# A change to a kernel

A Trainium2 kernel in Tile for eight cores. Each change is traced through the code before it is run; then its result is given, and at the end why.

## The inputs

From the reference program:

~~~python
D_MODEL = 1024
BATCH = 1
SEQ = 256
DEPTH = 2
SSM_WIDTH = D_MODEL // 2
SSM_GROUP = 16
SSM_GROUPS = SSM_WIDTH // SSM_GROUP
SSM_STATE = 64
ATTN_WIDTH = D_MODEL - SSM_WIDTH
ATTN_HEAD_DIM = 64
ATTN_HEADS = ATTN_WIDTH // (2 * ATTN_HEAD_DIM)
IN_COLS = SSM_WIDTH + 3 * ATTN_WIDTH
D_FF = 2752
N_EXPERTS = 8
TOP_K = 2
D_FF_EXPERT = 3584
N_DENSE = (DEPTH + 1) // 2
N_MOE = DEPTH // 2
Q_BLOCK = 128
NORM_EPS = 1e-6
STEP_MIN = 1e-3
STEP_MAX = 1e-1
kernel_name = "hymba_style_s5_diffattn_moe_encoder"
~~~

The reference program's inputs, by name, type and shape, before any split over the cores:

~~~text
x: bfloat16 [1, 256, 1024]
g_mix: bfloat16 [2, 1024]
w_in: bfloat16 [2, 1024, 2048]
ssm_lambda_re: bfloat16 [2, 2, 32, 64]
ssm_lambda_im: bfloat16 [2, 2, 32, 64]
ssm_log_step: bfloat16 [2, 2, 32]
ssm_b_re: bfloat16 [2, 2, 32, 64, 16]
ssm_b_im: bfloat16 [2, 2, 32, 64, 16]
ssm_c_re: bfloat16 [2, 2, 32, 16, 64]
ssm_c_im: bfloat16 [2, 2, 32, 16, 64]
ssm_d: bfloat16 [2, 512]
w_glu: bfloat16 [2, 512, 512]
b_glu: bfloat16 [2, 512]
g_ssm_out: bfloat16 [2, 512]
lambda_q1: bfloat16 [2, 64]
lambda_k1: bfloat16 [2, 64]
lambda_q2: bfloat16 [2, 64]
lambda_k2: bfloat16 [2, 64]
g_subln: bfloat16 [2, 128]
w_out: bfloat16 [2, 1024, 1024]
g_ffn: bfloat16 [2, 1024]
dense_w_gate: bfloat16 [1, 1024, 2752]
dense_w_up: bfloat16 [1, 1024, 2752]
dense_w_down: bfloat16 [1, 2752, 1024]
w_router: bfloat16 [1, 1024, 8]
b_router: bfloat16 [1, 8]
moe_w_gate: bfloat16 [1, 8, 1024, 3584]
moe_w_up: bfloat16 [1, 8, 1024, 3584]
moe_w_down: bfloat16 [1, 8, 3584, 1024]
g_final: bfloat16 [1024]
~~~

## The kernel

This version passes the check below. Parts that the changes do not touch are left out, as marked.

~~~python
import contextlib
import math
import concourse.bass as bass
from concourse import mybir
BF = mybir.dt.bfloat16
F32 = mybir.dt.float32
F16 = mybir.dt.float16
I32 = mybir.dt.int32
ALU = mybir.AluOpType
ACTF = mybir.ActivationFunctionType
AX = mybir.AxisListType
MESH = ("core_a", "core_b", "hbm")
RG = [list(range(8))]
EPS = 1e-6
NA, NB, NC_, ND = 2, 6, 2, 5
NP = NA + NB + NC_ + ND
DBG = False
DBGN = []
def input_shard_spec():
    return {
        "ssm_lambda_re": (None, None, MESH, None),
        "ssm_lambda_im": (None, None, MESH, None),
        "ssm_log_step": (None, None, MESH),
        "ssm_b_re": (None, None, MESH, None, None),
        "ssm_b_im": (None, None, MESH, None, None),
        "ssm_c_re": (None, None, MESH, None, None),
        "ssm_c_im": (None, None, MESH, None, None),
        "ssm_d": (None, MESH),
# ... lines 29 to 37 stand in the diff
    out = outs[0]
    V, S, G, T = nc.vector, nc.scalar, nc.gpsimd, nc.tensor
    pid = nc.partition_id()
    DBGN.clear()
    def dump(name, ap, shape, dt):
        if DBG:
            d = nc.dram_tensor("dbg_" + name, shape, dt)
            nc.sync.dma_start(out=d[tuple(slice(None) for _ in shape)], in_=ap)
            DBGN.append("dbg_" + name)
    st = contextlib.ExitStack()
    with st:
        cst = st.enter_context(tc.sbuf_pool(name="cst", bufs=1, side="left"))
        act = st.enter_context(tc.sbuf_pool(name="act", bufs=1, side="left"))
        act2 = act
        rga = st.enter_context(tc.sbuf_pool(name="rga", bufs=1, side="right"))
        wk = st.enter_context(tc.sbuf_pool(name="wk", bufs=2, side="left"))
        pps = st.enter_context(tc.psum_pool(name="pps", bufs=4))
        lst = st.enter_context(contextlib.ExitStack())
        ssm = lst.enter_context(tc.sbuf_pool(name="ssm", bufs=1, side="left"))
        wp = lst.enter_context(tc.sbuf_pool(name="wp", bufs=1, side="left"))
        fst = lst.enter_context(contextlib.ExitStack())
        fp = fst.enter_context(tc.sbuf_pool(name="fp", bufs=1, side="left"))
        tst = st.enter_context(contextlib.ExitStack())
        tmp_p = tst.enter_context(tc.sbuf_pool(name="tmp", bufs=1, side="right"))
        def ps():
            return pps.tile([128, 512], F32, name="ps", bufs=3)
        def pm():
            return pps.tile([128, 512], F32, name="pm", bufs=1)
        def pa():
            return pps.tile([128, 512], F32, name="pa")
        SYNC = mybir.DependencyInfo(mybir.DependencyClass.Sync, mybir.DependencyReason.DATA)
        def after(inst, prev):
            if prev is not None:
                tc.add_manual_dep(inst.ins, prev.ins.name, SYNC)
        ld = nc.sync.dma_start
        lstep = tmp_p.tile([128, 16], BF, name="lstep")
        ld(out=lstep[:], in_=ins["ssm_log_step"].rearrange("i d g -> (i d g)").unsqueeze(0).to_broadcast([128, 16]))
        lam16 = tmp_p.tile([16, 2, 2, 64], BF, name="lam16")
        for j, nm in enumerate(("ssm_lambda_re", "ssm_lambda_im")):
            ld(out=lam16[:, j], in_=ins[nm].rearrange("i d g p -> (i d g) p").unsqueeze(1).to_broadcast([16, 2, 64]))
        cn = tmp_p.tile([128, 2, 2, 64], BF, name="cn")
        for j, nm in enumerate(("ssm_c_re", "ssm_c_im")):
            ld(out=cn[:, :, j, :], in_=ins[nm].rearrange("i d g h p -> (d g h) i p"))
        braw = tmp_p.tile([16, 2, 1024], BF, name="braw")
        ld(out=braw[:, 0], in_=ins["ssm_b_re"].rearrange("i d g p h -> (i d g) (p h)"))
        ld(out=braw[:, 1], in_=ins["ssm_b_im"].rearrange("i d g p h -> (i d g) (p h)"))
        x_sb = act.tile([128, 2, 1024], BF, name="x_sb", tag="sA")
        ld(out=x_sb[:], in_=ins["x"][0].rearrange("(a p) d -> p a d", p=128))
        rowt = tmp_p.tile([50, 128], BF, name="rowt")
        ld(out=rowt[0:16], in_=ins["g_mix"].rearrange("i (k p) -> (i k) p", p=128))
        ld(out=rowt[16:32], in_=ins["g_ffn"].rearrange("i (k p) -> (i k) p", p=128))
        ld(out=rowt[32:40], in_=ins["g_final"].rearrange("(k p) -> k p", p=128))
        ld(out=rowt[40:48], in_=ins["g_ssm_out"].rearrange("i (k p) -> (i k) p", p=128))
        ld(out=rowt[48:50], in_=ins["g_subln"][:, :])
        w_u, w_qkv = [], []
        def load_win(i):
            wu = wp.tile([128, 8, 64], BF, name=f"wu{i}", tag="wu")
            wq = wp.tile([128, 8, 3, 128], BF, name=f"wq{i}", tag="wq")
            w_u.append(wu)
            w_qkv.append(wq)
            wr = ins["w_in"][i].rearrange("(k p) c -> p k c", p=128)
            first = ld(out=wu[:], in_=wr[:, :, bass.ds(pid * 64, 64)])
            for s in range(3):
                ld(out=wq[:, :, s, :], in_=wr[:, :, bass.ds((pid // 2) * 128 + 512 * (s + 1), 128)])
# ... lines 102 to 104 left out
        ld(out=d16[:], in_=ins["ssm_d"].rearrange("i (g h) -> h i g", h=16))
        lqk = tmp_p.tile([1, 4, 2, 64], BF, name="lqk")
        for j, nm in enumerate(("lambda_q1", "lambda_k1", "lambda_q2", "lambda_k2")):
            ld(out=lqk[:, j], in_=ins[nm].rearrange("(o i) d -> o i d", o=1))
        xo = tmp_p.tile([32, 1024], BF, name="xo")
        ld(out=xo[:], in_=ins["x"][0][bass.ds(pid * 32, 32), :])
        bglu = cst.tile([1, 2, 512], BF, name="bglu")
        ld(out=bglu[:], in_=ins["b_glu"].rearrange("(o i) c -> o i c", o=1))
        w_glu, w_out = [], []
        def load_wo(i, gate=None):
            w_glu.append(wp.tile([128, 4, 512], BF, name="wglu", tag="wglu"))
            w_out.append(wp.tile([128, 8, 1024], BF, name="wo", tag="wo"))
            after(ld(out=w_glu[i][:], in_=ins["w_glu"][i].rearrange("(r p) c -> p r c", p=128)), gate)
            after(ld(out=w_out[i][:, 4:8], in_=ins["w_out"][i][512:1024, :].rearrange("(r p) c -> p r c", p=128)), gate)
            after(ld(out=w_out[i][:, 0:4], in_=ins["w_out"][i][0:512, :].rearrange("(r p) c -> p r c", p=128)), gate)
        load_wo(0)
        FT = [(0, 128), (128, 128), (256, 88)]
        wfg = fp.tile([128, 8, 344], BF, name="wfg")
        wfu = fp.tile([128, 8, 344], BF, name="wfu")
        wfd = fp.tile([128, 3, 1024], BF, name="wfd")
        ld(out=wfg[:], in_=ins["dense_w_gate"][0].rearrange("(k p) c -> p k c", p=128))
        ld(out=wfu[:], in_=ins["dense_w_up"][0].rearrange("(k p) c -> p k c", p=128))
        ld(out=wfd[:, 0:2, :], in_=ins["dense_w_down"][0][0:256, :].rearrange("(k p) c -> p k c", p=128))
        ld(out=wfd[0:88, 2, :], in_=ins["dense_w_down"][0][256:344, :])
        brt = cst.tile([1, 8], BF, name="brt")
        ld(out=brt[:], in_=ins["b_router"][:, :])
# ... lines 131 to 147 stand in the diff
                wtiles.append(wload(pool, len(wtiles), f"{tag}{j}", gate))
        prefetch(rga, 0, NA, "ra")
        class InOrder:
            def __init__(self, eng):
                self.eng = eng
            def __getattr__(self, nm):
                fn = getattr(self.eng, nm)
                def call(*a, **k):
                    return tc.keep_in_program_order(fn(*a, **k))
                return call
        V, S, T, G = InOrder(nc.vector), InOrder(nc.scalar), InOrder(nc.tensor), InOrder(nc.gpsimd)
        iof = cst.tile([128, 256], F32, name="iof")
        G.iota(iof[:], [[1, 256]], base=0, channel_multiplier=0, allow_small_or_imprecise_dtypes=True)
        iop = cst.tile([128, 1], F32, name="iop")
        G.iota(iop[:], [[0, 1]], base=0, channel_multiplier=1, allow_small_or_imprecise_dtypes=True)
        NK = 50
        kv = tmp_p.tile([128, 2, NK], F32, name="kv")
# ... lines 165 to 173 left out
        ones = cst.tile([128, 128], BF, name="ones")
        V.memset(ones[:], 1.0)
        pih = cst.tile([128, 1], F32, name="pih")
        V.memset(pih[:], 1.570796)
        nhalf = cst.tile([128, 2], F32, name="nhalf")
        V.memset(nhalf[:], -0.5)
        ident = cst.tile([128, 128], BF, name="ident")
        V.tensor_scalar(out=ident[:], in0=iof[:, 0:128], scalar1=iop[:], scalar2=None, op0=ALU.is_equal)
        sg = cst.tile([128, 1], F32, name="sg")
        V.tensor_scalar(out=sg[:], in0=iop[:], scalar1=63.5, scalar2=-2.0, op0=ALU.is_gt, op1=ALU.mult)
        V.tensor_scalar(out=sg[:], in0=sg[:], scalar1=1.0, scalar2=None, op0=ALU.add)
        swp = cst.tile([128, 256], BF, name="swp")
        V.tensor_copy(swp[:, 0:128], ident[:])
        V.tensor_copy(swp[:, 128:192], ident[:, 64:128])
        V.tensor_scalar(out=swp[:, 192:256], in0=ident[:, 0:64], scalar1=-1.0, scalar2=None, op0=ALU.mult)
        ssw = swp[:, 128:256]
        kv8 = tmp_p.tile([128, 8, NK], F32, name="kv8")
        for d in range(2):
            V.tensor_copy(kv8[:, d * 4 : d * 4 + 4], kv[:, d].unsqueeze(1).to_broadcast([128, 4, NK]))
        def pow1(dst, src, n, scale):
            m = wk.tile([128, 2], F32, name="pw_m")
            nc.gpsimd.tensor_scalar(out=m[:, 0:n], in0=src, scalar1=scale, scalar2=EPS, op0=ALU.mult, op1=ALU.add)
            nc.gpsimd.tensor_tensor(out=dst, in0=m[:, 0:n], in1=nhalf[:, 0:n], op=ALU.pow)
        def spin(n, dep=None, eng=None):
            p = pm()
            eng = eng or nc.tensor
            for j in range(n):
                after(eng.matmul(p[:], ident[:], swp[:, 0:256].unsqueeze(1).to_broadcast([128, 2, 256]), start=True, stop=True), dep if j == 0 else None)
        step = tmp_p.tile([128, 16], F32, name="step")
        S.activation(step[:], lstep[:], ACTF.Exp)
        p = ps()
        for j in range(2):
            T.matmul(p[:, j * 16 : j * 16 + 16], lam16[:, j].rearrange("q d p -> q (d p)"), ident[0:16, 0:16], start=True, stop=True)
        lm = tmp_p.tile([128, 2, 16], F32, name="lm")
        V.tensor_copy(lm[:], p[:, 0:32].rearrange("p (j q) -> p j q", j=2))
        at = tmp_p.tile([128, 2, 16], F32, name="at")
        V.tensor_tensor(out=at[:, 0], in0=lm[:, 0], in1=step[:], op=ALU.mult)
        V.scalar_tensor_tensor(out=at[:, 1], in0=lm[:, 1], scalar=1.0 / (2 * math.pi), in1=step[:], op0=ALU.mult, op1=ALU.mult)
        p_b = ps()
        bv = braw[:].rearrange("q c (p h) -> q h (c p)", h=16)
        for hh in range(16):
            T.matmul(p_b[:, hh * 16 : hh * 16 + 16], bv[:, hh], ident[0:16, 0:16], start=True, stop=True)
        p_c = ps()
        for i in range(2):
            T.matmul(p_c[:, i * 128 : i * 128 + 128], cn[:, i].rearrange("q a p -> q (a p)"), ident[:], start=True, stop=True)
# ... lines 219 to 225 left out
        def ssm_tables(i, V, S, G, between=None, gate=None):
# ... lines 227 to 229 left out
            after(V.tensor_tensor(out=kt[:], in0=kv8[:], in1=at[:, 1, q0 : q0 + 8].unsqueeze(2).to_broadcast([128, 8, NK]), op=ALU.mult), gate)
            ka = tmp_p.tile([128, 8, 18], F32, name="ka")
            after(V.tensor_tensor(out=ka[:], in0=kv8[:, :, 0:18], in1=at[:, 0, q0 : q0 + 8].unsqueeze(2).to_broadcast([128, 8, 18]), op=ALU.mult), gate)
            rho = tmp_p.tile([128, 8, 18], F32, name="rho")
            S.activation(rho[:], ka[:], ACTF.Exp)
            rnd = tmp_p.tile([128, 8, NK], F32, name="rnd")
            V.tensor_scalar(out=rnd[:], in0=kt[:], scalar1=MAGIC, scalar2=MAGIC, op0=ALU.add, op1=ALU.subtract)
            V.tensor_tensor(out=kt[:], in0=kt[:], in1=rnd[:], op=ALU.subtract)
            S.activation(sn[:], kt[:], ACTF.Sin, scale=TWO_PI)
            V.scalar_tensor_tensor(out=rnd[:], in0=kt[:], scalar=-1.0, in1=kt[:], op0=ALU.mult, op1=ALU.max)
            S.activation(co[:], rnd[:], ACTF.Sin, scale=-TWO_PI, bias=pih[:])
# ... lines 241 to 244 left out
            G.tensor_copy(RD[:, 0:4], rho[:, 0:4, 8:9].to_broadcast([128, 4, 32]))
            G.tensor_copy(RD[:, 4:8], rho[:, 4:8, 0:1].to_broadcast([128, 4, 32]))
# ... lines 247 to 277 left out
        for i in range(2):
            w1_m.append(ssm.tile([128, 8, 144], F16, name=f"w1_{i}"))
            w2_m.append(ssm.tile([128, 8, 128], F16, name=f"w2_{i}"))
            win_m.append(ssm.tile([128, 8, 256], F16, name=f"win_{i}"))
            mm_m.append(ssm.tile([128, 4, 128], F16, name=f"mm_{i}"))
        bc4 = lambda t, n: t.unsqueeze(2).to_broadcast([128, 8, n, 16])
        ac4 = lambda t, n: t.unsqueeze(3).to_broadcast([128, 8, n, 16])
        def ssm_build(i, V, G, S, gate=None):
# ... lines 286 to 320 left out
        def ssm_build2(i, parts, V, gate=None):
# ... lines 322 to 324 left out
            after(V.tensor_tensor(out=w1v, in0=u1[:], in1=u2[:], op=ALU.add), gate)
            t1 = tmp_p.tile([128, 8, 8, 16], F32, name="t1")
            t1i = V.tensor_tensor(out=t1[:], in0=ac4(LA[:, :, 9:17], 8), in1=bc4(Bb1[:], 8), op=ALU.mult)
            after(t1i, gate)
            wb = tmp_p.tile([128, 8, 128], F16, name="wb")
            mk["wb"] = V.tensor_tensor(out=wb[:].rearrange("p q (j h) -> p q j h", h=16), in0=t1[:], in1=t2[:], op=ALU.subtract)
            return wb
        def ssm_w2(i, T, S, gate=None):
            w1, w2 = w1_m[i], w2_m[i]
            for d in range(2):
                p = ps()
                o = 16 if d == 0 else 0
                after(T.matmul(p[:], ssw, w1[:, d * 4 : d * 4 + 4, o : o + 128], start=True, stop=True), gate if d == 0 else None)
                S.copy(w2[:, d * 4 : d * 4 + 4, :].rearrange("p q c -> p (q c)"), p[:])
        def ssm_win(i, wb, T, S, V, gate=None):
            win = win_m[i]
            for q in range(0, 8, 2):
                p = ps()
                for r in range(2):
                    after(T.matmul(p[:, r * 256 : r * 256 + 256], wb[:, q + r], swp[:], start=True, stop=True), gate)
                dst = win[:, q : q + 2, :].rearrange("p q c -> p (q c)")
                if q % 4:
                    V.tensor_copy(dst, p[:])
                else:
                    S.copy(dst, p[:])
        def ssm_local(i, T, V, gate=None):
            w1, mm = w1_m[i], mm_m[i]
            p = pm()
            for g in range(4):
                for l in range(8):
                    c0 = g * 128 + 112 - 16 * l
                    after(T.matmul(p[:, g * 128 + 16 * l : g * 128 + 128], bpad[i][:, c0 : c0 + 128], w1[:, g, 0 : 128 - 16 * l], start=(l == 0), stop=False), gate if l == 0 else None)
                for l in range(8):
                    c0 = (4 + g) * 128 + 112 - 16 * l
                    T.matmul(p[:, g * 128 : g * 128 + 16 * l + 16], bpad[i][:, c0 : c0 + 128], w1[:, 4 + g, 128 - 16 * l : 144], start=False, stop=(l == 7))
            for g in range(4):
                V.scalar_tensor_tensor(out=mm[:, g], in0=ident[:], scalar=dsk[:, i * 4 + g : i * 4 + g + 1], in1=p[:, g * 128 : g * 128 + 128], op0=ALU.mult, op1=ALU.add)
        rs0 = cst.tile([128, 2], F32, name="rs0")
        pow1(rs0[:], ss[:], 2, 1.0 / 1024)
        S.activation(xn[:, 0], x_sb[:, 0], ACTF.Copy, scale=rs0[:, 0:1])
        S.activation(xn[:, 1], x_sb[:, 1], ACTF.Copy, scale=rs0[:, 1:2])
        p = ps()
        T.matmul(p[:, 0:50], rowt[:], ident[0:50, 0:50], start=True, stop=True)
        gvt = cst.tile([128, 50], F32, name="gvt")
# ... lines 369 to 372 left out
        for k in range(8):
            p = pa()
            for a in range(2):
                T.matmul(p[:, a * 128 : a * 128 + 128], xn[:, a, k * 128 : k * 128 + 128], ident[:], start=True, stop=True)
            S.activation(hT[:, k], p[:, 0:256], ACTF.Copy, scale=gvf[:, 0, k : k + 1])
        p_d = ps()
        T.matmul(p_d[:, 0:8], d16r[:].rearrange("p l h -> p (l h)"), d16[:].rearrange("p i g -> p (i g)"), start=True, stop=True)
        dsk = cst.tile([128, 8], F32, name="dsk")
        V.tensor_copy(dsk[:], p_d[:, 0:8])
        bsel = cst.tile([64, 4, 240], BF, name="bsel")
        nc.gpsimd.memset(bsel[:], 0.0)
        nc.gpsimd.tensor_copy(bsel[:, :, 112:128], ident[0:64, 0:64].rearrange("p (g h) -> p g h", h=16))
        V, S, G = nc.vector, nc.scalar, nc.gpsimd
        with tc.issue_after(mk["wb"].ins):
            tab = tmp_p.tile([128, 3, 8], F32, name="tab")
            V.tensor_copy(tab[:, 2], iof[:, 0:8])
            for c in range(2):
                V.memset(tab[:, 0].rearrange("p (a b) -> p a b", b=2)[:, :, c], float(c))
            for c in range(4):
                V.memset(tab[:, 1, 2 * c : 2 * c + 2], -(2.0 ** (-2.0 * (c + 1))))
            cs = cst.tile([128, 3], F32, name="cs")
            V.tensor_copy(cs[:], tab[:, :, bass.ds(pid, 1)].rearrange("p a o -> p (a o)"))
            b1 = cs[:, 0:1]
            b0t = cst.tile([128, 1], F32, name="b0t")
            V.tensor_scalar(out=b0t[:], in0=b1, scalar1=-1.0, scalar2=1.0, op0=ALU.mult, op1=ALU.add)
            relf = tmp_p.tile([128, 256], F32, name="relf")
            tqp = cst.tile([128, 1], F32, name="tqp")
            V.scalar_tensor_tensor(out=tqp[:], in0=b1, scalar=128.0, in1=iop[:], op0=ALU.mult, op1=ALU.add)
            V.tensor_scalar(out=relf[:], in0=iof[:], scalar1=tqp[:], scalar2=None, op0=ALU.subtract)
            rel = cst.tile([128, 256], BF, name="rel")
            V.scalar_tensor_tensor(out=rel[:], in0=relf[:], scalar=-1.0, in1=relf[:], op0=ALU.mult, op1=ALU.max)
            nsl = cst.tile([128, 128], BF, name="nsl")
            V.tensor_scalar(out=nsl[:], in0=ident[:], scalar1=cs[:, 1:2], scalar2=None, op0=ALU.mult)
            fsel = cst.tile([128, 8, 176], BF, name="fsel")
            G.memset(fsel[:], 0.0)
            idl = ident[:].rearrange("p (l h) -> p l h", h=16)
            V.tensor_scalar(out=fsel[:, :, 48:64], in0=idl, scalar1=b0t[:], scalar2=None, op0=ALU.mult)
            V.tensor_scalar(out=fsel[:, :, 112:128], in0=idl, scalar1=b1, scalar2=None, op0=ALU.mult)
            gsof = cst.tile([128, 2, 4], F32, name="gsof")
            V.tensor_scalar(out=gsof[:].rearrange("p i r -> p (i r)"), in0=gvt[:, 40:48], scalar1=0.5, scalar2=None, op0=ALU.mult)
            gsm = cst.tile([128, 2, 2], F32, name="gsm")
            linit = [0.8 - 0.6 * math.exp(-0.3 * i) for i in range(2)]
            for i in range(2):
                V.tensor_scalar(out=gsm[:, i, 0:1], in0=gvt[:, 48 + i : 49 + i], scalar1=b0t[:], scalar2=1.0 - linit[i], op0=ALU.mult, op1=ALU.mult)
                V.tensor_scalar(out=gsm[:, i, 1:2], in0=gvt[:, 48 + i : 49 + i], scalar1=b1, scalar2=1.0 - linit[i], op0=ALU.mult, op1=ALU.mult)
            one1 = cst.tile([1, 128], F32, name="one1")
            G.memset(one1[:], 1.0)
            epsr = cst.tile([1, 32], F32, name="epsr")
            G.memset(epsr[:], EPS)
            ones_d = cst.tile([128, 128], BF, name="ones_d")
# ... lines 423 to 430 stand in the diff
        T = nc.tensor
        def rsq(dst, src, n):
            y = wk.tile([128, 32], F32, name="nt_y")[:, 0:n]
            t = wk.tile([128, 32], F32, name="nt_t")[:, 0:n]
            V.tensor_scalar(out=y.bitcast(I32), in0=src.bitcast(I32), scalar1=-0.5, scalar2=1597463007.0, op0=ALU.mult, op1=ALU.add)
            for it in range(2):
                V.tensor_tensor(out=t, in0=y, in1=y, op=ALU.mult)
                V.scalar_tensor_tensor(out=t, in0=t, scalar=-0.5, in1=src, op0=ALU.mult, op1=ALU.mult)
                V.scalar_tensor_tensor(out=dst if it else y, in0=t, scalar=1.5, in1=y, op0=ALU.add, op1=ALU.mult)
        nlam = cst.tile([128, 2], F32, name="nlam")
        def load_lam():
            lpr = tmp_p.tile([1, 2, 2, 64], F32, name="lpr")
            for j in range(2):
                after(G.tensor_tensor(out=lpr[:, j], in0=lqk[:, 2 * j], in1=lqk[:, 2 * j + 1], op=ALU.mult), mk["kT"])
            lsm = cst.tile([1, 2, 2], F32, name="lsm")
            V.tensor_reduce(out=lsm[:], in_=lpr[:], axis=AX.X, op=ALU.add)
            lex = cst.tile([1, 4], F32, name="lex")
            S.activation(lex[:], lsm[:].rearrange("o a b -> o (a b)"), ACTF.Exp)
            lam = cst.tile([1, 2], F32, name="lam")
            V.tensor_tensor(out=lam[:], in0=lex[:, 2:4], in1=lex[:, 0:2], op=ALU.subtract)
            for i in range(2):
                V.tensor_scalar(out=lam[:, i : i + 1], in0=lam[:, i : i + 1], scalar1=-linit[i], scalar2=None, op0=ALU.add)
# ... lines 453 to 455 left out
        xT = cst.tile([128, 8, 32], F32, name="xT")
        def load_xT():
            p = pm()
            for k in range(8):
                T.matmul(p[:, k * 32 : k * 32 + 32], xo[:, k * 128 : k * 128 + 128], ident[0:32, 0:32], start=True, stop=True)
            S.copy(xT[:], p[:, 0:256].rearrange("p (k t) -> p k t", k=8))
        def norm_T(gi, name, hi_lo=False):
# ... lines 463 to 465 left out
            G.tensor_tensor(out=xg[:], in0=xT[:], in1=gvf[:, gi].unsqueeze(2).to_broadcast([128, 8, 32]), op=ALU.mult)
            p = ps()
# ... lines 468 to 472 left out
            return xg, rs[:].unsqueeze(1).to_broadcast([128, 8, 32])
        def exchange(dst, src, **kw):
            with tc.collective(replica_groups=RG, shared_outs=[dst], sems=1) as cc:
                (recv,) = cc.sems
                inc = cc.remote_dma_broadcast_einops(dst, src, remote_sem=recv, **kw)
                cc.wait_inc(recv, inc, acquire=[dst])
        def mixer(i, rhs):
            T = T0 if i == 0 else nc.tensor
            win, w1, w2, mm = win_m[i], w1_m[i], w2_m[i], mm_m[i]
            p_u = pa()
# ... lines 483 to 488 left out
            p_q = pa()
            for k in range(8):
                T.matmul(p_q[:, 0:256], w_qkv[i][:, k, 0], rhs(k), start=(k == 0), stop=(k == 7))
            p = pa()
# ... lines 493 to 498 left out
            S.copy(U[:, 1], pv[:, :, ::-1])
            if i == 0:
                ssm_win(0, wb0, T, S, V)
            p_P, p_Q = ps(), ps()
# ... lines 503 to 507 left out
            p_k = pa()
            for k in range(8):
                T.matmul(p_k[:, 0:256], w_qkv[i][:, k, 1], rhs(k), start=(k == 0), stop=(k == 7))
            p_v = pa()
# ... lines 512 to 514 left out
            S.copy(vT[:], p_v[:, 0:256])
            p_v = pa()
            for a in range(2):
                T.matmul(p_v[:, a * 128 : a * 128 + 128], vT[:, a * 128 : a * 128 + 128], ident[:], start=True, stop=True)
            kT = act.tile([128, 256], F16, name="kT")
            mk["kT"] = S.copy(kT[:], p_k[:, 0:256])
            vv = act.tile([128, 2, 128], F16, name="vv")
            S.copy(vv[:].rearrange("p a e -> p (a e)"), p_v[:, 0:256])
# ... lines 523 to 525 left out
            V.scalar_tensor_tensor(out=q2[:], in0=p_q[:, 128:256], scalar=b1, in1=qs[:], op0=ALU.mult, op1=ALU.add)
# ... lines 527 to 553 left out
            p_y = ps()
# ... lines 555 to 602 left out
            of = act.tile([128, 128], F32, name="of")
# ... lines 604 to 607 left out
            on = act.tile([128, 128], F16, name="on")
# ... lines 609 to 686 left out
        for fi, (f0, fn) in enumerate(FT):
            pg = ps()
# ... lines 689 to 692 left out
            pu = ps()
            for k in range(8):
                T.matmul(pu[0:fn, 0:256], wfu[:, k, f0 : f0 + fn], H0v[:, :, k], start=(k == 0), stop=(k == 7))
            tg = wk.tile([128, 256], F32, name="tg")
            S.activation(tg[0:fn], pg[0:fn, 0:256], ACTF.Tanh, scale=0.5)
            V.scalar_tensor_tensor(out=tg[0:fn], in0=tg[0:fn], scalar=1.0, in1=pg[0:fn, 0:256], op0=ALU.add, op1=ALU.mult)
            V.scalar_tensor_tensor(out=ff[0:fn, fi], in0=tg[0:fn], scalar=0.5, in1=pu[0:fn, 0:256], op0=ALU.mult, op1=ALU.mult)
        load_wo(1, mk["ff"])
        parts1 = ssm_build(1, V, G, S, mk["ff"])
        snd0 = act.tile([128, 8, 8, 32], F16, name="snd0", tag="sB")
        for dp in range(4):
            pd = ps()
            for r in range(2):
                dt = dp * 2 + r
                for fi, (f0, fn) in enumerate(FT):
                    T.matmul(pd[:, r * 256 : r * 256 + 256], wfd[0:fn, fi, dt * 128 : dt * 128 + 128], ff[0:fn, fi], start=(fi == 0), stop=(fi == 2))
            src = pd[:].rearrange("p (d s t) -> p s d t", d=2, s=8)
            dst = snd0[:, :, dp * 2 : dp * 2 + 2, :]
            if dp % 2:
                g_sn = V.tensor_copy(dst, src)
            else:
                S.copy(dst, src)
# ... lines 715 to 728 left out
        rgb = st.enter_context(tc.sbuf_pool(name="rgb", bufs=1, side="right", reuse_waits="tile"))
        H1v = H1[:].rearrange("p r (k t) -> p r k t", k=8)
        mixer(1, lambda k: H1v[:, :, k])
        rgc = st.enter_context(tc.sbuf_pool(name="rgc", bufs=1, side="right", reuse_waits="tile"))
# ... lines 733 to 737 left out
        hf = act2.tile([128, 8, 32], F32, name="hf")
        V.tensor_tensor(out=hf[:], in0=xg[:], in1=rsb, op=ALU.mult)
        ms = act2.tile([128, 256], F16, name="ms")
        extk = act2.tile([1, 3], F32, name="extk")
        for j, m in enumerate((127.0, 255.0, 511.0)):
            G.memset(extk[:, j : j + 1], m)
        gs = act2.tile([128, 64], F16, name="gs")
        hhi = ms[:, 0:256].rearrange("p (k t) -> p k t", k=8)
        S.copy(hhi, hf[:])
        hlo = act2.tile([128, 8, 32], F16, name="hlo")
        V.tensor_tensor(out=hlo[:], in0=hf[:], in1=hhi, op=ALU.subtract)
        p = ps()
        T.matmul(p[0:32, 0:8], ones[0:1, 0:32], brt[:], start=True, stop=False)
# ... lines 751 to 754 left out
        lg = act2.tile([32, 8], F32, name="lg")
        V.tensor_copy(lg[:], p[0:32, 0:8])
        mx8 = act2.tile([32, 8], F32, name="mx8")
        V.max(mx8[:], lg[:])
        nm1 = act2.tile([32, 1], F32, name="nm1")
        V.tensor_scalar(out=nm1[:], in0=mx8[:, 0:1], scalar1=-1.0, scalar2=None, op0=ALU.mult)
        el = act2.tile([32, 8], F32, name="el")
        S.activation(el[:], lg[:], ACTF.Exp, bias=nm1[:])
        gt = act2.tile([32, 8], F32, name="gt")
        gsum = act2.tile([32, 1], F32, name="gsum")
        V.scalar_tensor_tensor(out=gt[:], in0=lg[:], scalar=mx8[:, 1:2], in1=el[:], op0=ALU.is_ge, op1=ALU.mult, accum_out=gsum[:])
        V.reciprocal(gsum[:], gsum[:])
        V.tensor_scalar(out=gt[:], in0=gt[:], scalar1=gsum[:], scalar2=None, op0=ALU.mult)
        idf = act2.tile([32, 32], F32, name="idf")
        G.tensor_copy(idf[:], ident[0:32, 0:32])
        p = ps()
# ... lines 771 to 773 left out
        V.tensor_tensor(out=gs[0:8, 32:64], in0=p[0:8, 0:32], in1=gs[0:8, 0:32], op=ALU.subtract)
        lag = act2.tile([8, 32], F16, name="lag")
        V.tensor_copy(lag[:], gs[0:8, 32:64])
        mk["gs"] = V.tensor_copy(lag[:], lag[:])
        prefetch(rgc, 1, NC_ - 1, "rc", mk["gs"])
        lst.close()
        mwk = st.enter_context(tc.sbuf_pool(name="mwk", bufs=1, side="left", reuse_waits="tile"))
        rgs = st.enter_context(contextlib.ExitStack())
        rgd = rgs.enter_context(tc.sbuf_pool(name="rgd", bufs=1, side="right", reuse_waits="tile"))
        H2 = act2.tile([128, 8, 256], F16, name="H2")
        Gx = act2.tile([128, 8, 64], F16, name="Gx")
        with tc.collective(replica_groups=RG, shared_outs=[H2[:], Gx[:]], sems=2) as cc:
            rh, rg = cc.sems
            n_h = cc.remote_dma_broadcast_einops(H2[:], ms[:], remote_sem=rh, repeat="R p f -> S p R f")
            n_g = cc.remote_dma_broadcast_einops(Gx[:], gs[:], remote_sem=rg, repeat="R p f -> S p R f")
            cc.wait_inc(rh, n_h, acquire=[H2[:]])
            cc.wait_inc(rg, n_g, acquire=[Gx[:]])
        H2v = H2[:].rearrange("p r (k t) -> p r k t", k=8)
        gall = act2.tile([8, 2, 8, 32], F16, name="gall")
        mk["h2"] = V.tensor_copy(gall[:], Gx[0:8].rearrange("e r (h t) -> e h r t", h=2))
        prefetch(rgd, 0, ND, "rd", mk["gs"])
# ... lines 795 to 826 stand in the diff
            for kk in range(2):
                p = W4[2 * a + kk]
                for k in range(4):
                    T.matmul(p[:, k * 128 : k * 128 + 128], H2c[:, kk * 4 + k, a * 4 : a * 4 + 4].rearrange("p r t -> p (r t)"), ident[:], start=True, stop=True)
                if kk:
                    V.tensor_copy(htk[:, a, kk * 512 : kk * 512 + 512], p[:])
                else:
                    S.copy(htk[:, a, kk * 512 : kk * 512 + 512], p[:])
        snd1 = act2.tile([128, 8, 8, 32], F16, name="snd1", tag="sC")
        def wtile(n):
            if n < NP:
# ... lines 838 to 945 stand in the diff
        finp = st.enter_context(tc.sbuf_pool(name="finp", bufs=1, side="right", reuse_waits="tile"))
        xg, rsb = norm_T(4, "fin")
        fo = finp.tile([128, 8, 32], F16, name="fo")
        V.tensor_tensor(out=fo[:], in0=xg[:], in1=rsb, op=ALU.mult)
        fr = finp.tile([32, 1024], BF, name="fr")
        for kk in range(2):
            p = ps()
            for k in range(4):
                T.matmul(p[0:32, k * 128 : k * 128 + 128], fo[:, kk * 4 + k], ident[:], start=True, stop=True)
            if kk:
                V.tensor_copy(fr[:, 512:1024], p[0:32, :])
            else:
                S.copy(fr[:, 0:512], p[0:32, :])
        fa = finp.tile([32, 8, 1024], BF, name="fa")
        exchange(fa[:], fr[:], repeat="R p f -> S p R f")
        nc.sync.dma_start(out=out[0].rearrange("(r p) d -> p r d", p=32), in_=fa[:])
~~~

## The check

Each version is built for the chip and then run in the instruction-level simulator with its race detector on. The run must end, and the outputs must be finite and agree with the reference within bounds. A version can fail by a data race, a semaphore race, a deadlock, NaN or inf, wrong values, a read of memory that it has not written, or a refusal by the build. The simulator fills memory that was never written with NaN and refuses most reads of bytes that still belong to an earlier tile. Tile gives a tile its slot at its first write; tiles of one tag take their slots in the order in which the code first writes them, while other ready work may be reordered; a deadlock over slots is found when the kernel is built.

## Change 1, to the kernel above

~~~diff
--- before.py
+++ after.py
@@ -29,9 +29,9 @@
         "dense_w_gate": (None, None, MESH),
         "dense_w_up": (None, None, MESH),
         "dense_w_down": (None, MESH, None),
-        "moe_w_gate": (None, MESH, None, None),
-        "moe_w_up": (None, MESH, None, None),
-        "moe_w_down": (None, MESH, None, None),
+        "moe_w_gate": (None, ("core_a", "core_b"), None, "hbm"),
+        "moe_w_up": (None, ("core_a", "core_b"), None, "hbm"),
+        "moe_w_down": (None, ("core_a", "core_b"), "hbm", None),
     }
 def kernel(tc, ins, outs):
     nc = tc.nc
@@ -131,17 +131,24 @@
         wrt = cst.tile([128, 8, 8], BF, name="wrt")
         ld(out=wrt[:], in_=ins["w_router"][0].rearrange("(k p) e -> p k e", p=128))
         mk = {}
-        wge = ins["moe_w_gate"][0, 0].rearrange("(k p) f -> p k f", p=128)
-        wue = ins["moe_w_up"][0, 0].rearrange("(k p) f -> p k f", p=128)
-        wde = ins["moe_w_down"][0, 0].rearrange("(k p) f -> p k f", p=128)
+        wge = [ins["moe_w_gate"][0, e].rearrange("(k p) f -> p k f", p=128) for e in range(2)]
+        wue = [ins["moe_w_up"][0, e].rearrange("(k p) f -> p k f", p=128) for e in range(2)]
+        wde = [ins["moe_w_down"][0, e].rearrange("(k p) f -> p k f", p=128) for e in range(2)]
         wtiles = []
-        def wsrc(n):
-            fg = n // 3
-            return (wge[:, :, fg * 512 : fg * 512 + 512], wue[:, :, fg * 512 : fg * 512 + 512], wde[:, fg * 4 : fg * 4 + 4, :])[n % 3]
+        def wparts(fg):
+            if fg == 3:
+                return [(0, 1, 0, 6), (1, 1, 1, 0)]
+            return [(0, 2, fg // 4, 2 * fg - 7 * (fg // 4))]
         def wload(pool, n, tag, gate=None):
             t = pool.tile([128, 4096], BF, name=f"we{n}", tag=tag)
-            v = t[:].rearrange("p (k c) -> p k c", k=(8, 8, 4)[n % 3])
-            after(ld(out=v, in_=wsrc(n)), gate)
+            fg, m = n // 3, n % 3
+            v = t[:].rearrange("p (k c) -> p k c", k=(8, 8, 4)[m])
+            for h, hn, e, l in wparts(fg):
+                if m < 2:
+                    d = ld(out=v[:, :, h * 256 : (h + hn) * 256], in_=(wge, wue)[m][e][:, :, l * 256 : (l + hn) * 256])
+                else:
+                    d = ld(out=v[:, h * 2 : (h + hn) * 2, :], in_=wde[e][:, l * 2 : (l + hn) * 2, :])
+                after(d, gate)
             return v
         def prefetch(pool, j0, cnt, tag, gate=None):
             for j in range(j0, j0 + cnt):
@@ -423,8 +430,11 @@
             G.memset(ones_d[:], 1.0 / 1024)
             ones_g = cst.tile([128, 128], BF, name="ones_g")
             G.memset(ones_g[:], 1.0 / 2048)
-            onehot = cst.tile([8, 1], BF, name="onehot")
-            V.tensor_scalar(out=onehot[:], in0=iop[0:8], scalar1=cs[0:8, 2:3], scalar2=None, op0=ALU.is_equal)
+            onehot = cst.tile([8, 2], BF, name="onehot")
+            ebase = cst.tile([8, 1], F32, name="ebase")
+            V.tensor_tensor(out=ebase[:], in0=cs[0:8, 2:3], in1=cs[0:8, 0:1], op=ALU.subtract)
+            for e in range(2):
+                V.tensor_scalar(out=onehot[:, e : e + 1], in0=iop[0:8], scalar1=ebase[:], scalar2=float(e), op0=ALU.subtract, op1=ALU.is_equal)
             tri = cst.tile([128, 128], BF, name="tri")
             V.tensor_scalar(out=tri[:], in0=iof[:, 0:128], scalar1=iop[:], scalar2=None, op0=ALU.is_gt)
         T0 = T
@@ -795,32 +805,37 @@
         p = ps()
         for a in range(2):
             for h in range(2):
-                T.matmul(p[:, a : a + 1], gall[:, h, a * 4 : a * 4 + 4].rearrange("e r t -> e (r t)"), onehot[:], start=(h == 0), stop=(h == 1))
-        gown = act2.tile([128, 2], F32, name="gown")
-        V.tensor_copy(gown[:], p[:, 0:2])
-        s01 = act2.tile([128, 2], BF, name="s01")
-        V.tensor_scalar(out=s01[:], in0=gown[:], scalar1=0.0, scalar2=None, op0=ALU.is_gt)
-        ghl = act2.tile([128, 2, 2], F16, name="ghl")
+                T.matmul(p[:, a * 2 : a * 2 + 2], gall[:, h, a * 4 : a * 4 + 4].rearrange("e r t -> e (r t)"), onehot[:], start=(h == 0), stop=(h == 1))
+        gown = act2.tile([128, 4], F32, name="gown")
+        V.tensor_copy(gown[:], p[:, 0:4])
+        s01 = act2.tile([128, 4], BF, name="s01")
+        V.tensor_scalar(out=s01[:], in0=p[:, 0:4], scalar1=0.0, scalar2=None, op0=ALU.is_gt)
+        p = ps()
+        T.matmul(p[:, 4:6], ones[:], s01[:, 0:2], start=True, stop=False)
+        T.matmul(p[:, 4:6], ones[:], s01[:, 2:4], start=False, stop=True)
+        T.matmul(p[:, 0:2], tri[:], s01[:, 0:2], start=True, stop=True)
+        T.matmul(p[:, 2:4], ones[:], s01[:, 0:2], start=True, stop=False)
+        T.matmul(p[:, 2:4], tri[:], s01[:, 2:4], start=False, stop=True)
+        ext_n = act2.tile([1, 2], I32, name="ext_n")
+        V.tensor_scalar(out=ext_n[:], in0=p[0:1, 4:6], scalar1=16.0, scalar2=None, op0=ALU.max)
+        posm = act2.tile([128, 4], F32, name="posm")
+        V.scalar_tensor_tensor(out=posm[:], in0=s01[:], scalar=-4096.0, in1=p[:, 0:4], op0=ALU.mult, op1=ALU.add)
+        V.tensor_scalar(out=posm[:], in0=posm[:], scalar1=4096.0, scalar2=None, op0=ALU.add)
+        sel = mwk.tile([128, 2, 2, 256], BF, name="sel")
+        for e in range(2):
+            for a in range(2):
+                V.tensor_scalar(out=sel[:, e, a], in0=iof[:], scalar1=posm[:, a * 2 + e : a * 2 + e + 1], scalar2=None, op0=ALU.is_equal)
+        ghl = act2.tile([128, 4, 2], F16, name="ghl")
         V.tensor_copy(ghl[:, :, 0], gown[:])
         V.tensor_tensor(out=ghl[:, :, 1], in0=gown[:], in1=ghl[:, :, 0], op=ALU.subtract)
-        p = ps()
-        T.matmul(p[:, 0:1], tri[:], s01[:, 0:1], start=True, stop=True)
-        T.matmul(p[:, 1:2], ones[:], s01[:, 0:1], start=True, stop=False)
-        T.matmul(p[:, 1:2], tri[:], s01[:, 1:2], start=False, stop=True)
-        T.matmul(p[:, 2:3], ones[:], s01[:, 0:1], start=True, stop=False)
-        T.matmul(p[:, 2:3], ones[:], s01[:, 1:2], start=False, stop=True)
-        posm = act2.tile([128, 2], F32, name="posm")
-        V.scalar_tensor_tensor(out=posm[:], in0=s01[:], scalar=-4096.0, in1=p[:, 0:2], op0=ALU.mult, op1=ALU.add)
-        V.tensor_scalar(out=posm[:], in0=posm[:], scalar1=4096.0, scalar2=None, op0=ALU.add)
         ext_f = act2.tile([1, 4], F32, name="ext_f")
-        V.tensor_scalar(out=ext_f[:, 0:1], in0=p[0:1, 2:3], scalar1=16.0, scalar2=None, op0=ALU.max)
-        V.scalar_tensor_tensor(out=ext_f[:, 1:4], in0=p[0:1, 2:3].to_broadcast([1, 3]), scalar=128.5, in1=extk[:], op0=ALU.is_gt, op1=ALU.mult)
-        V.tensor_scalar(out=ext_f[:, 1:4], in0=ext_f[:, 1:4], scalar1=1.0, scalar2=None, op0=ALU.add)
-        ext = act2.tile([1, 4], I32, name="ext")
-        V.tensor_copy(ext[:], ext_f[:])
+        V.tensor_reduce(out=ext_f[:, 3:4], in_=p[0:1, 4:6], axis=AX.X, op=ALU.max)
+        V.scalar_tensor_tensor(out=ext_f[:, 0:3], in0=ext_f[:, 3:4].to_broadcast([1, 3]), scalar=128.5, in1=extk[:], op0=ALU.is_gt, op1=ALU.mult)
+        ext_m = act2.tile([1, 3], I32, name="ext_m")
+        V.tensor_scalar(out=ext_m[:], in0=ext_f[:, 0:3], scalar1=1.0, scalar2=None, op0=ALU.add)
         H2c = act2.tile([128, 8, 8, 32], F16, name="H2c", tag="sA")
-        V.tensor_copy(H2c[:, 0:4], H2v[:, :, 0:4].rearrange("p r k t -> p k r t"))
-        S.copy(H2c[:, 4:8], H2v[:, :, 4:8].rearrange("p r k t -> p k r t"))
+        V.tensor_copy(H2c[:, 0:6], H2v[:, :, 0:6].rearrange("p r k t -> p k r t"))
+        S.copy(H2c[:, 6:8], H2v[:, :, 6:8].rearrange("p r k t -> p k r t"))
         htk = act2.tile([128, 2, 1024], F16, name="htk", tag="sB")
         W4 = [ps(), ps(), ps(), pm()]
         for a in range(2):
@@ -838,108 +853,143 @@
                 return wtiles[n]
             j = (n - NP) % (NA + NB)
             return wload(rga, n, f"ra{j}") if j < NA else wload(rgb, n, f"rb{j - NA}")
+        T, V, S = InOrder(nc.tensor), InOrder(nc.vector), InOrder(nc.scalar)
         sh = {}
-        for key, eng, engt, cols in (("T", nc.tensor, mybir.EngineType.PE, (0, 1, 2)), ("V", nc.vector, mybir.EngineType.DVE, (3,)), ("S", nc.scalar, mybir.EngineType.Activation, (3,))):
-            for c in cols:
-                lim = (256, 128, 256, 512)[c]
-                val = nc.values_load(ext[0:1, c : c + 1], engines=[engt], min_val=1, max_val=lim)
-                sh[key, c] = eng.shape_register(c + 1)
-                sh[key, c, "i"] = eng.move_shape([sh[key, c]], [[(1, val), (1, 1), (1, 1), (1, 1)]])
+        def extent(key, c, src, lim):
+            eng, engt = {"T": (nc.tensor, mybir.EngineType.PE), "V": (nc.vector, mybir.EngineType.DVE), "S": (nc.scalar, mybir.EngineType.Activation)}[key]
+            val = nc.values_load(src, engines=[engt], min_val=1, max_val=lim, skip_runtime_bounds_check_because="a count of at most 256 tokens, raised to 16, or one of two constants")
+            sh[key, c] = eng.shape_register(c + 1)
+            sh[key, c, "i"] = eng.move_shape([sh[key, c]], [[(1, val), (1, 1), (1, 1), (1, 1)]])
+        for e in range(2):
+            extent("T", e, ext_n[0:1, e : e + 1], 256)
         def dyn(ap, key, c):
             return ap.shape_from_register(sh[key, c])
         NOSYNC = mybir.DependencyInfo(mybir.DependencyClass.NoSync, mybir.DependencyReason.DATA)
         def follow(inst, prev):
             tc.add_manual_dep(inst.ins, prev.ins.name, NOSYNC)
         def mm(c, out, lhsT, rhs, **kw):
-            inst = nc.tensor.matmul(dyn(out, "T", c), lhsT, dyn(rhs, "T", c), **kw)
+            inst = T.matmul(dyn(out, "T", c), lhsT, dyn(rhs, "T", c), **kw)
             follow(inst, sh["T", c, "i"])
             return inst
-        sel = mwk.tile([128, 2, 256], BF, name="sel")
-        for a in range(2):
-            V.tensor_scalar(out=sel[:, a], in0=iof[:], scalar1=posm[:, a : a + 1], scalar2=None, op0=ALU.is_equal)
-        hg = mwk.tile([128, 8, 256], BF, name="hg")
-        for k0 in range(0, 8, 2):
-            p = W4[k0 // 2]
-            for k in range(2):
-                for a in range(2):
-                    mm(0, p[:, k * 256 : k * 256 + 256], htk[:, a, (k0 + k) * 128 : (k0 + k) * 128 + 128], sel[:, a], start=(a == 0), stop=(a == 1))
-            dst = hg[:, k0 : k0 + 2].rearrange("p k n -> p (k n)")
-            if k0 % 4:
-                V.tensor_copy(dst, p[:])
-            else:
-                S.copy(dst, p[:])
-        selT = mwk.tile([128, 2, 256], BF, name="selT")
-        gsl = mwk.tile([128, 2], F32, name="gsl")
-        def token_side():
+        hg = mwk.tile([128, 2, 8, 256], BF, name="hg")
+        selT = mwk.tile([128, 2, 2, 256], BF, name="selT")
+        gsl = mwk.tile([128, 2, 2], F32, name="gsl")
+        ysl = []
+        def gather(e):
+            for k0 in range(0, 8, 2):
+                p = W4[k0 // 2]
+                for k in range(2):
+                    for a in range(2):
+                        mm(e, p[:, k * 256 : k * 256 + 256], htk[:, a, (k0 + k) * 128 : (k0 + k) * 128 + 128], sel[:, e, a], start=(a == 0), stop=(a == 1))
+                dst = hg[:, e, k0 : k0 + 2].rearrange("p k n -> p (k n)")
+                if k0 % 4:
+                    V.tensor_copy(dst, p[:])
+                else:
+                    S.copy(dst, p[:])
+        def token_side(e):
             for b in range(2):
                 p = W4[2 * b]
                 for a in range(2):
-                    T.matmul(p[:, a * 128 : a * 128 + 128], sel[:, a, b * 128 : b * 128 + 128], ident[:], start=True, stop=True)
+                    T.matmul(p[:, a * 128 : a * 128 + 128], sel[:, e, a, b * 128 : b * 128 + 128], ident[:], start=True, stop=True)
                 for a in range(2):
-                    T.matmul(p[:, 256:258], sel[:, a, b * 128 : b * 128 + 128], ghl[:, a], start=(a == 0), stop=(a == 1))
-                V.tensor_copy(selT[:, b], p[:, 0:256])
-                V.tensor_reduce(out=gsl[:, b : b + 1], in_=p[:, 256:258], axis=AX.X, op=ALU.add)
-        p_y = [pa() for _ in range(4)]
-        for p in p_y:
-            V.memset(p[:], 0.0)
-        for fg in range(7):
-            wg, wu, wd = (wtile(3 * fg + j) for j in range(3))
-            am = mwk.tile([128, 4, 256], BF, name="am", tag="am", bufs=2)
-            for h in range(2):
-                pg, pu = W4[2 * h], W4[2 * h + 1]
-                for w, pp in ((wg, pg), (wu, pu)):
-                    for f in range(2):
-                        for k in range(8):
-                            mm(0, pp[:, f * 256 : f * 256 + 256], w[:, k, (h * 2 + f) * 128 : (h * 2 + f) * 128 + 128], hg[:, k], start=(k == 0), stop=(k == 7))
-                tg = mwk.tile([128, 512], F32, name="tgm", tag="tgm", bufs=2)
-                S.activation(tg[:], pg[:], ACTF.Tanh, scale=0.5)
-                V.scalar_tensor_tensor(out=tg[:], in0=tg[:], scalar=1.0, in1=pg[:], op0=ALU.add, op1=ALU.mult)
-                V.scalar_tensor_tensor(out=am[:, h * 2 : h * 2 + 2].rearrange("p f n -> p (f n)"), in0=tg[:], scalar=0.5, in1=pu[:], op0=ALU.mult, op1=ALU.mult)
+                    T.matmul(p[:, 256:258], sel[:, e, a, b * 128 : b * 128 + 128], ghl[:, a * 2 + e], start=(a == 0), stop=(a == 1))
+                V.tensor_copy(selT[:, e, b], p[:, 0:256])
+                V.tensor_reduce(out=gsl[:, e, b : b + 1], in_=p[:, 256:258], axis=AX.X, op=ALU.add)
+        def to_slots(e, yT):
+            for b in range(2):
+                for h in range(2):
+                    p = W4[2 * b + h]
+                    for d in range(4):
+                        o, l = p[:, d * 128 : d * 128 + 128], yT[:, h * 4 + d, b * 128 : b * 128 + 128]
+                        if b:
+                            mm(2, o, l, ident[:], start=True, stop=True)
+                        else:
+                            T.matmul(o, l, ident[:], start=True, stop=True)
+                    dst, src, sc = ysl[e][:, b, h * 512 : h * 512 + 512], p[:], gsl[:, e, b : b + 1]
+                    key = "S" if h else "V"
+                    if b:
+                        dst, src = dyn(dst, key, 4), dyn(src, key, 4)
+                    if h:
+                        i_ = S.activation(dst, src, ACTF.Copy, scale=sc)
+                    else:
+                        i_ = V.tensor_scalar(out=dst, in0=src, scalar1=sc, scalar2=None, op0=ALU.mult)
+                    if b:
+                        follow(i_, sh[key, 4, "i"])
+        def up(q):
+            e, l, fg, h = q // 7, q % 7, q // 2, q % 2
+            if h == 0:
+                tiles[fg] = [wtile(3 * fg + j) for j in range(3)]
+            pg, pu = W4[2 * h], W4[2 * h + 1]
+            for w, pp in zip(tiles[fg], (pg, pu)):
+                for f in range(2):
+                    for k in range(8):
+                        mm(e, pp[:, f * 256 : f * 256 + 256], w[:, k, (h * 2 + f) * 128 : (h * 2 + f) * 128 + 128], hg[:, e, k], start=(k == 0), stop=(k == 7))
+            tg = mwk.tile([128, 512], F32, name="tgm", tag="tgm", bufs=2)
+            S.activation(tg[:], pg[:], ACTF.Silu)
+            am = mwk.tile([128, 2, 256], BF, name="am", tag="am", bufs=3)
+            V.tensor_tensor(out=am[:].rearrange("p f n -> p (f n)"), in0=tg[:], in1=pu[:], op=ALU.mult)
+            return am
+        def down(q, am):
+            e, l, fg, h = q // 7, q % 7, q // 2, q % 2
+            wd, p_y = tiles[fg][2], p_ys[e]
             for dt in range(8):
-                for f in range(4):
-                    mm(0, p_y[dt // 2][:, (dt % 2) * 256 : (dt % 2) * 256 + 256], wd[:, f, dt * 128 : dt * 128 + 128], am[:, f], start=False, stop=(fg == 6 and f == 3), skip_group_check=True)
-            if fg == 0:
-                token_side()
-        ysl = mwk.tile([128, 2, 1024], F16, name="ysl")
-        nc.gpsimd.memset(ysl[:], 0.0)
-        yT = mwk.tile([128, 8, 256], F16, name="yT")
-        for j, p in enumerate(p_y):
-            dst = yT[:, j * 2 : j * 2 + 2].rearrange("p d n -> p (d n)")
-            if j % 2:
-                V.tensor_copy(dst, p[:])
-            else:
-                S.copy(dst, p[:])
-        for b in range(2):
-            for h in range(2):
-                p = W4[2 * b + h]
-                for d in range(4):
-                    o, l = p[:, d * 128 : d * 128 + 128], yT[:, h * 4 + d, b * 128 : b * 128 + 128]
-                    if b:
-                        mm(1, o, l, ident[:], start=True, stop=True)
-                    else:
-                        T.matmul(o, l, ident[:], start=True, stop=True)
-                dst, src, sc = ysl[:, b, h * 512 : h * 512 + 512], p[:], gsl[:, b : b + 1]
-                if b:
-                    key = "S" if h else "V"
-                    dst, src = dyn(dst, key, 3), dyn(src, key, 3)
-                if h:
-                    i_ = S.activation(dst, src, ACTF.Copy, scale=sc)
+                for f in range(2):
+                    mm(e, p_y[dt // 2][:, (dt % 2) * 256 : (dt % 2) * 256 + 256], wd[:, h * 2 + f, dt * 128 : dt * 128 + 128], am[:, f], start=False, stop=(l == 6 and f == 1), skip_group_check=True)
+            if l < 6:
+                return None
+            yT = act2.tile([128, 8, 256], F16, name="yT", tag="sA")
+            for j, p in enumerate(p_y):
+                dst = yT[:, j * 2 : j * 2 + 2].rearrange("p d n -> p (d n)")
+                if j % 2:
+                    V.tensor_copy(dst, p[:])
                 else:
-                    i_ = V.tensor_scalar(out=dst, in0=src, scalar1=sc, scalar2=None, op0=ALU.mult)
-                if b:
-                    follow(i_, sh[key, 3, "i"])
+                    S.copy(dst, p[:])
+            if e == 0:
+                sums()
+            return yT
+        def sums():
+            p_ys.append([pa() for _ in range(4)])
+            for p in p_ys[-1]:
+                V.memset(p[:], 0.0)
+        tiles, p_ys, ams, yTs = {}, [], {}, {}
+        sums()
+        gather(0)
+        for q in range(15):
+            if q < 14:
+                ams[q] = up(q)
+            if q:
+                yTs[q - 1] = down(q - 1, ams[q - 1])
+            if q == 1:
+                gather(1)
+                for tag in ("H2", "sB"):
+                    ysl.append(act2.tile([128, 2, 1024], F16, name="ysl", tag=tag))
+                    nc.gpsimd.memset(ysl[-1][:, 1], 0.0)
+            elif q == 3:
+                token_side(0)
+                token_side(1)
+                extent("T", 2, ext_m[0:1, 0:1], 128)
+                extent("T", 3, ext_m[0:1, 1:2], 256)
+                extent("V", 4, ext_m[0:1, 2:3], 512)
+                extent("S", 4, ext_m[0:1, 2:3], 512)
+            elif q == 9:
+                to_slots(0, yTs[6])
+        to_slots(1, yTs[13])
         for dp in range(4):
             pd = W4[dp]
             for r in range(2):
                 dt = dp * 2 + r
-                T.matmul(pd[:, r * 256 : r * 256 + 256], ysl[:, 0, dt * 128 : dt * 128 + 128], selT[:, 0], start=True, stop=False)
-                mm(2, pd[:, r * 256 : r * 256 + 256], ysl[:, 1, dt * 128 : dt * 128 + 128], selT[:, 1], start=False, stop=True)
+                o, c0 = pd[:, r * 256 : r * 256 + 256], dt * 128
+                T.matmul(o, ysl[0][:, 0, c0 : c0 + 128], selT[:, 0, 0], start=True, stop=False)
+                mm(3, o, ysl[0][:, 1, c0 : c0 + 128], selT[:, 0, 1], start=False, stop=False)
+                T.matmul(o, ysl[1][:, 0, c0 : c0 + 128], selT[:, 1, 0], start=False, stop=False)
+                mm(3, o, ysl[1][:, 1, c0 : c0 + 128], selT[:, 1, 1], start=False, stop=True)
             src = pd[:].rearrange("p (d s t) -> p s d t", d=2, s=8)
             dst = snd1[:, :, dp * 2 : dp * 2 + 2, :]
             if dp % 2:
                 V.tensor_copy(dst, src)
             else:
                 S.copy(dst, src)
+        T, V, S = nc.tensor, nc.vector, nc.scalar
         reduce_add(act2, snd1[:].rearrange("p s d t -> p s (d t)"), "rv0")
         dump("x3", xT[:], [128, 8, 32], F32)
         rgs.close()
~~~

### Trace

**1. Hunks.**
- Spec: expert weights go from one expert per core to two experts (`core_a`, `core_b`) with half of the 3584 hidden columns (`"hbm"`).
- Loads: `wparts`; `wload` may issue two DMAs into one tile.
- `onehot` becomes `[8, 2]`, with a new `ebase`.
- Routing: `gown`, `s01`, `posm` widen to 4 columns; `ext` becomes `ext_n`/`ext_m`; `sel` moves up; the H2c split moves to 6/2.
- Expert body: `hg`, `selT`, `gsl` per expert; `ysl` in tags `H2`/`sB`, `yT` in `sA`; `am` with three buffers; shape registers up to index 5; Silu; a software pipeline of 15 trips with T, V, S in program order.

**2. Do shards and blocks match?** Each core holds gate `[1,2,1024,1792]` and down `[1,2,1792,1024]`; 1792 = 7·256, so there are 14 half-blocks per core.
`wparts`: fg 0, 1, 2 give expert 0, l = 0, 2, 4. fg 3 gives (e0, l=6) in half 0 and (e1, l=0) in half 1. fg 4, 5, 6 give e1 with 2·fg−7 = 1, 3, 5, covering 1..6.
In the body q=6 is e0, l=6, fg 3, h 0; q=7 is e1, l=0, fg 3, h 1; q=13 is e1, l=6, fg 6, h 1. Down rows run to `(l + hn) * 2` = 14, exactly 1792/128. Both halves of tiles 9, 10 and 11 are written, each DMA with its own `after`. The indices agree.

**3. Does the one-hot name the right experts?** `tab[:, 0]` holds the parity of its index and `tab[:, 2]` the index, so `ebase` = pid − pid%2. The test `(iop - ebase) == e` picks experts 2·(pid//2)+e. MESH lists `hbm` last, so the pair differing in parity shares `(core_a, core_b)`. With the passing code's expert equal to pid, this is consistent.

**4. Routing arithmetic.** Gate matmuls write `p[:, a*2 : a*2+2]`, so columns are a·2+e. Group a=1 starts after a=0 has ended; the start clears bits, not data.
In the second bank, 4:6 sums both halves per expert, 0:2 is `tri` on a=0, and 2:4 is `ones` on a=0 plus `tri` on a=1. Each group finishes before the next start. `posm[:, a*2+e]` feeds `sel[:, e, a]`, and `ghl[:, a*2+e]` uses the same order.
`ext_n` is 16..256. `ext_m` is (128, 256, 512) when the larger count exceeds 128, otherwise ones; limits 128, 256, 512 match. Using the maximum merely does extra work for the smaller expert.
`ext_f[:, 3:4]` is written by the reduce before the read, and columns 0:3 do not overlap it.

**5. Operands.** The new GpSimd memsets touch SBUF only. The VectorE multiply takes `tg` from SBUF and `pu` from PSUM: one PSUM input, which the Trainium skill's PSUM page permits. `ebase` and `cs` start at partition 0, so no quadrants differ. `Silu` is in the list of ScalarE functions on the Trainium skill's ScalarE page; whether the simulator evaluates it is not settled by printed lines.

**6. PSUM slots.** `ps` has 3, `pm` 1, `pa` 4: eight banks. W4 keeps ps×3 and pm; `p_ys[0]` keeps the four pa.
Can the second `sums()` starve? It runs in `down(6)` after all four copies to `yT`. V has copied banks 1 and 3, S banks 0 and 2. V's memset of bank 0 waits on S, which waits only on finished matmuls. `down(7)` runs at q=8, when `p_ys[1]` exists. No cycle.

**7. Accumulation in `p_y`.** Matmuls use `start=False` onto a memset zero, which the Trainium skill's PSUM page calls safe on trn2 whatever the stale bits. Columns at or above the count stay zero, so full reads into `yT` are defined. The stop falls at l=6, f=1, the last for each `dt`.

**8. Pipeline order.** q=0: up(0). q=1: up(1), down(0), gather(1). q=2: up(2), down(1).
up(2) reuses W4[0], W4[1] after gather(1)'s copies. hg[:, 1] is first read at q=7. am(3) needs am(0) released, and down(0) came at q=1. tgm(2) needs multiply 0, earlier on V. At q=3 token_side uses W4[0] and W4[2] after up(3). At q=9 to_slots(0) reads `yTs[6]`, set at q=7. At q=14 only down(13) runs, then to_slots(1). Every wait points backwards on all three ordered engines.

**9. Are stale columns dangerous?** `gather` and `up` write n columns but read 512. The htk transposes fill all four W4 banks completely, so nothing is unwritten. Stale entries in `hg` and `am` lie past n and are cut by the dynamic `rhs`. They are gate, activation or 0/1 values, and `am` is never fed back into `pg`, so growth to infinity has no path.

**10. Borrowed slots.** `ysl[0]` follows H2: 2·1024·2 = 4096 bytes, the same as 8·256·2. H2's last readers are the H2c copies, and remote writes ended at `cc.wait_inc(rh, n_h, acquire=[H2[:]])`.
`ysl[1]` follows htk, whose last reader is gather(1), written just before the memset.
`yT` follows H2c, read only by the transposes to htk. The second yT (down(13)) follows to_slots(0) at q=9 in code. First-write order thus agrees with read order.

**11. Is `ysl` fully written?** Only `[:, 1]` is memset; `[:, 0]` is written statically by b=0 for both halves. With extent 1, b=1 writes one column from a PSUM column that matmul d=0 has written, its value zero. Final `mm(3, ...)` then adds zero.
The four matmuls per output region have one start and one stop, with no other start in between.

**12. Registers and weights.** Each extent has its own index: T 1..4, V and S 5. `follow` puts users behind `move_shape`, so none is rewritten under a reader. The index limit is not printed.
`wtile` for n=15..20 at q=10 and q=12 reuses ra0, ra1, rb0..rb3, whose readers (tiles 0..5) finished by down(3).

**13. Space.** In mwk: sel +1024, hg +4096, selT +1024, am −1024, ysl −4096, yT −4096, so it shrinks. act gains only small tiles.

**14. Weighing.** No failing access was found. The riskiest new accesses are the borrowed slots, above all `ysl[1]` over htk, closed by `gather(1)` preceding its memset. What remains is unseen builder limits on register index 5 and Silu support. The forecast is a pass.

Verdict before the run: it passes the check (chance of passing: 83 in 100).

### Result

The version passed the check.

## Why change 1 passed

A near version deadlocked:

~~~text
concourse.bass_interp.DeadlockException: Deadlock detected!
Tile pa_2297 (needed by I-2301, InstMemset from kernel.py::163) is waiting for a slot of tag 'pa' (without tag= or offset=, a tile's tag is its name) of pool 'pps' (bufs=4); all of that tag's slots are held by pa_1868, pa_1870, pa_2295, pa_2296.
If the tiles on a line above must be live at the same time, raise bufs= for their tag or give some of them another tag.
Core 0, ins I-2302, InstMemset from kernel.py::163 deadlocked waiting for instruction I-2301, InstMemset from kernel.py::163 to start in instruction I-2302
[cut]
~~~

From that version to this one:

~~~diff
--- before.py
+++ after.py
@@ -920,8 +920,4 @@
             if h == 0:
                 tiles[fg] = [wtile(3 * fg + j) for j in range(3)]
-            if l == 0:
-                p_ys.append([pa() for _ in range(4)])
-                for p in p_ys[e]:
-                    V.memset(p[:], 0.0)
             pg, pu = W4[2 * h], W4[2 * h + 1]
             for w, pp in zip(tiles[fg], (pg, pu)):
@@ -949,6 +945,13 @@
                 else:
                     S.copy(dst, p[:])
+            if e == 0:
+                sums()
             return yT
+        def sums():
+            p_ys.append([pa() for _ in range(4)])
+            for p in p_ys[-1]:
+                V.memset(p[:], 0.0)
         tiles, p_ys, ams, yTs = {}, [], {}, {}
+        sums()
         gather(0)
         for q in range(15):
~~~

The place most easily broken is the hand-over of the four `pa` banks from expert 0's sums to expert 1's. Pool `pps` gives that tag four slots, so each tile of `p_ys[1]` can be first written only once a tile of `p_ys[0]` is released, that is, after that tile's copy into `yT`.

In the passing version `sums()` is called in `down(6)`, after the loop that copies the four banks with V and S. The memsets therefore stand behind V's two copies in V's program order.

The near version called `pa()` and `V.memset(p[:], 0.0)` in `up(q)` where `l == 0`. For expert 1 that is `up(7)`, and the loop runs `up(q)` before `down(q - 1, ...)`. The memsets were thus written ahead of `down(6)`, whose matmuls and copies are the last uses of the old banks. With V as `InOrder`, the V copies of banks 1 and 3 must follow memsets that need those banks.

The message fits: two slots are held by `pa_2295` and `pa_2296`, likely new sums that took banks freed by the S copies, and two by `pa_1868` and `pa_1870`, likely old ones left to V's copies. The rule, slots held until the last use plus program order on V, comes from the message and the code.

On a chip. No chip run of this version is shown, and a pass in the simulator leaves that open.

The trace in hindsight. The forecast was right. Step 6 decided it: it asked whether the second `sums()` can starve and closed it with V's copies of banks 1 and 3 and S's of 0 and 2 preceding the memsets. The near run's message confirms that this was the live risk. Step 8's claim, "Every wait points backwards on all three ordered engines", holds as a statement about code order: whatever PE, ScalarE and VectorE wait for, one another and the loads included, is written earlier. Step 9's list of stale values is incomplete: `to_slots(0)` at q=9 also leaves expert 0's outputs in the W4 banks; they are finite, so its conclusion stands. Step 10 is wrong that the remote writes ended at `cc.wait_inc`: that call only declares the count and holds no engine. The H2c copies, which read the acquired H2, wait for the count, and `ysl[0]` takes the slot only after them, so the slot is still safe. Step 14 named the borrowed slots as the riskiest accesses, while the near run broke at the `pa` banks of step 6. Step 13's "mwk ... shrinks" recounts: +1024 +4096 +1024 −1024 −4096 −4096 is −3072 bytes, so it holds. The pass settles the step 5 doubt about Silu and the step 12 doubt about register index 5, for the build and simulator only.

To carry over. When a software pipeline gives all slots of a tag to a second set of tiles, check that their first writes stand after the last reads of the first set in the program order of any engine that does both.
